# A change to a kernel

A Trainium2 kernel in raw Bass. Each change is traced through the code before it is run; then its result is given, and at the end why.

## The inputs

From the reference program:

~~~python
D_MODEL = 1024
BATCH = 1
SEQ = 512
DEPTH = 2
NSA_HEADS = 8
NSA_KV_HEADS = 2
NSA_GROUP = NSA_HEADS // NSA_KV_HEADS
HEAD_DIM = 64
ROPE_DIMS = HEAD_DIM // 4
ROPE_THETA = 500000.0
CMP_BLOCK = 32
CMP_STRIDE = 16
CMP_HIDDEN = 2 * HEAD_DIM
SLC_BLOCK = 64
SLC_TOPK = 16
WINDOW = 512
Q_BLOCK = 128
SLC_Q_CHUNK = 32
NSA_WIDTH = NSA_HEADS * HEAD_DIM
KV_WIDTH = NSA_KV_HEADS * HEAD_DIM
S5_WIDTH = 256
S5_GROUP_CH = 16
S5_GROUPS = S5_WIDTH // S5_GROUP_CH
S5_STATE = 64
N_BRANCHES = 2
N_EXPERT_GROUPS = 4
EXPERTS_PER_GROUP = 8
N_EXPERTS = N_EXPERT_GROUPS * EXPERTS_PER_GROUP
EXPERT_TOP_K = 2
EXPERT_FF = 512
MOE_BLOCK = 128
RMS_EPS = 1e-6
NEG_BIG = -1e30
IN_COLS = NSA_WIDTH + 6 * KV_WIDTH + 3 * NSA_HEADS + S5_WIDTH + N_BRANCHES * D_MODEL
kernel_name = 'hybrid_nsa_s5_hiermoe_trunk'
~~~

The reference program's inputs, by name, type and shape:

~~~text
x: float32 [1, 512, 1024]
positions: int32 [1, 512]
norm_mix: float32 [2, 1024]
norm_ffn: float32 [2, 1024]
w_in: float32 [2, 1024, 3608]
q_gain: float32 [2, 64]
k_gain: float32 [2, 64]
cmp_k_pos: float32 [2, 32, 64]
cmp_k_w1: float32 [2, 2048, 128]
cmp_k_w2: float32 [2, 128, 64]
cmp_v_pos: float32 [2, 32, 64]
cmp_v_w1: float32 [2, 2048, 128]
cmp_v_w2: float32 [2, 128, 64]
s5_a_re: float32 [2, 16, 64]
s5_a_im: float32 [2, 16, 64]
s5_log_dt: float32 [2, 16]
s5_b_re: float32 [2, 16, 64, 16]
s5_b_im: float32 [2, 16, 64, 16]
s5_c_re: float32 [2, 16, 16, 64]
s5_c_im: float32 [2, 16, 16, 64]
s5_d: float32 [2, 256]
s5_glu: float32 [2, 256, 512]
proj_nsa: float32 [2, 512, 1024]
proj_s5: float32 [2, 256, 1024]
w_out: float32 [2, 1024, 1024]
router_group: float32 [2, 1024, 4]
router_group_bias: float32 [2, 4]
router_expert: float32 [2, 1024, 32]
router_expert_bias: float32 [2, 32]
expert_gate: float32 [2, 32, 1024, 512]
expert_up: float32 [2, 32, 1024, 512]
expert_down: float32 [2, 32, 512, 1024]
~~~

## The kernel

This version passes the check below. Parts that the changes do not touch are left out, as marked.

~~~python
from contextlib import ExitStack
import itertools
import numpy as np
import concourse.bass as bass
from concourse import mybir
F32 = mybir.dt.float32
I32 = mybir.dt.int32
BF16 = mybir.dt.bfloat16
ALU = mybir.AluOpType
ACT = mybir.ActivationFunctionType
AX = mybir.AxisListType
P = 128
D = 1024
S = 512
NT = S // P
KD = D // P
DEPTH = 2
HEADS = 8
KVH = 2
GRP = HEADS // KVH
DH = 64
HALF = 8
NCMP = 31
CSTR = 16
CBLK = 32
NST = 8
# ... lines 27 to 29 left out
CH = 2 * SCH
NE = 32
FF = 512
KF = FF // P
CAP = 64
# ... lines 35 to 48 left out
GATES = [0, 1, 2, 3, 8, 9, 10, 11, 12, 13, 14, 15, 4, 5, 6, 7]
CHUNKS = ([("w_in", C_Q, KD, CW), ("w_in", C_Q + CW, KD, CW), ("w_in", C_KS, KD, CW), ("w_in", C_U, KD, CW),
           ("w_in", C_KC, KD, CW)]
          + [("w_in", C_GA + CW * (g // 2), KD, CW) for g in GATES[::2]]
# ... lines 53 to 55 left out
RING_AT = [0, 1, 2] + [3, 3] + [(c + 2) % NRING for c in range(5, len(CHUNKS))]
# ... lines 57 to 66 left out
FILL = [("gate", i) for i in GATES[:12]] + [("z", m) for m in range(4)] + [("gate", i) for i in GATES[12:]]
FIDX = {g: i for i, g in enumerate(FILL)}
FLEN = [KD if g[0] == "gate" else 2 for g in FILL]
# ... lines 70 to 77 left out
NEAR = [(t, half) for t in range(4) for half in range(2)]
NEAR_BANK = [4, 0, 6, 2]
def fill_steps():
    at = list(itertools.accumulate(x for n in FILL_AT for x in (n, 1)))
    ends = [sum(FLEN[:i + 1]) - FILL_AHEAD for i in range(len(FILL))]
# ... lines 83 to 85 left out
def fills_ending(step):
    return [i for i in range(FILLED, len(FILL)) if FILL_STEP[i] == step]
# ... lines 88 to 90 left out
def head_cols(i):
    return slice((NCMP + 1) * i, (NCMP + 1) * (i + 1))
# ... lines 93 to 96 left out
def trunk(nc, a, out):
    with ExitStack() as ctx:
        def sb(name, shape, dt=F32):
            return ctx.enter_context(nc.sbuf_tensor(name, shape, dt))
        sems = {"mix": [], "exp": []}
        def sem(name, part="mix"):
            s = ctx.enter_context(nc.semaphore(name))
            if part:
                sems[part].append(s)
            return s
        x = sb("x", [P, NT, D])
        h = sb("h", [P, NT, D])
        hT = sb("hT", [P, KD, S])
        raw = h
        mergedT = hT
        spare_slot = sb("spare_slot", [P, KD * FF])
        KB = 256
        arena = sb("arena", [P, 130 * KB])
        decay = sb("decay", [P, NST])
        def view(at_kb, *shape):
            n = int(np.prod(shape))
            v = arena[:, int(at_kb * KB):int(at_kb * KB) + n]
            names = "abcd"[:len(shape)]
            if len(shape) == 1:
                return v
            return v.rearrange(f"p ({' '.join(names)}) -> p {' '.join(names)}", **dict(zip(names, shape)))
        slots = [spare_slot] + [view(k, KD * FF) for k in (114, 0, 16, 32, 48)] + [h.rearrange("p t d -> p (t d)")]
        slots += [view(k, KD * FF) for k in (64, 80)] + [hT.rearrange("p k s -> p (k s)")]
        NSLOT = len(slots)
        BODY = 8
        LOADS = 6 * BODY
        KINDS = ("gate", "up", "down")
        def uses(s):
            return len(range(s, LOADS, NSLOT))
        def last_load(s):
            return s + NSLOT * (uses(s) - 1)
        def slot_of(i):
# ... lines 134 to 139 stand in the diff
        xg = view(96, KD, 2 * CAP)
        xrow = view(100, D + NROOT)
        hid = view(104.25, FF)
        actT = view(106.25, KF, P)
        yslot = view(110, D)
        ytok = [slots[8 + t // 2].rearrange("p (t k d) -> p t k d", t=2, k=2)[:, t % 2] for t in (2, 3, 0, 1)]
        share = spare_slot[:, 0:NT * P].rearrange("p (t c) -> p t c", t=NT)
        share_b = spare_slot[:, NT * P:2 * NT * P].rearrange("p (t c) -> p t c", t=NT)
        diag = spare_slot[:, 3 * NT * P:3 * NT * P + 2 * P].rearrange("p (k c) -> p k c", k=2)
        shareT = spare_slot[:, 2 * NT * P:3 * NT * P].rearrange("p (t c) -> p t c", t=NT)
        ring = [view(8 * i, KD * CW) for i in range(NRING)]
        gates = view(32, 16, S)
        qT = view(64, GRP, S)
        kT = view(72, 2, S)
        w_last = view(64, KD, CW + 24)
        k2 = view(76, 2, KVH + 1, S // 2)
        w1 = view(82, 2, 16, P)
        prob = view(76, 2, GRP, S)
        pT = view(92, 4, S)
        oT = view(100, GRP, S)
        lb = view(100, 2, NST, S5L, CH)
        qn = [view(126 + 2 * t, 512) for t in range(2)] + [view(100 + 2 * t, 512) for t in range(2)]
        s5x = view(100, 2, NST, S5J)
        s5in = view(32, 2, NST, P)
        s5out = view(40, 2, NST, S5L, CH)
        s5w = [view(48 + 4 * i, NST, S5J) for i in range(4)]
        c_rows = view(108, 2, 2, DH)
        kcraw, kcn = (view(108 + i / 2, P) for i in range(2))
        vcs = view(126, 2, P)
        kcT = view(127, KVH, NCMP + 1)
# ... lines 170 to 196 left out
        before = h[:, 2, 0:P]
# ... lines 198 to 251 left out
        y_rows = nc.dram_tensor("y_rows", (2 * S, D), F32, kind="Internal").ap()
        cnt = sb("cnt", [P, 13])
        rounds = sb("rounds", [P, 2], I32)
        bank = ctx.enter_context(nc.psum_tensor("bank", [P, 8, 512], F32))
# ... lines 256 to 266 left out
        exp_chain = sem("exp_chain", "exp")
# ... lines 268 to 297 left out
        fill_evac = sem("fill_evac")
# ... lines 299 to 325 left out
        xt_copied = sem("xt_copied")
        member_ready = sem("member_ready")
        slots_ready = sem("slots_ready")
        table_mm = sem("table_mm")
        table_ready = sem("table_ready", "exp")
        shares_ready = sem("shares_ready", "exp")
        shares_turned = sem("shares_turned", "exp")
        shares_copied = sem("shares_copied", "exp")
        y_blank = sem("y_blank", "exp")
        y_near = sem("y_near", "exp")
        diag_ready = sem("diag_ready", "exp")
        r_exp_in = sem("r_exp_in")
        r_exp = sem("r_exp")
        prefix_mm = sem("prefix_mm")
        rounds_ready = sem("rounds_ready", "exp")
        slot_in = [sem(f"slot_in{i}", "exp") for i in range(NSLOT)]
        gate_free = sem("gate_free", "exp")
        up_free = sem("up_free", "exp")
        down_free = sem("down_free", "exp")
        x_out = sem("x_out", "exp")
        slot_copied = sem("slot_copied", "exp")
        row_copied = sem("row_copied", "exp")
        yslot_free = sem("yslot_free", "exp")
        rows_in = sem("rows_in", "exp")
        xt_done = sem("xt_done", "exp")
        xg_ready = sem("xg_ready", "exp")
        silu_done = sem("silu_done", "exp")
        act_ready = sem("act_ready", "exp")
        at_done = sem("at_done", "exp")
        at_ready = sem("at_ready", "exp")
        y_ready = sem("y_ready", "exp")
        y_out = sem("y_out", "exp")
        half_done = sem("half_done", "exp")
        comb_step = sem("comb_step", "exp")
        y_tok = [sem(f"y_tok{i}", "exp") for i in range(NT)]
        act_chain = sem("act_chain")
        dve_chain = sem("dve_chain")
        N_POOL = 21
        N_IDENT = 9
        EMPTY = 4096
        N_ROUTE_IN = 16 * 6
        N_MIX_IN = 16 * (4 + 2 + 2 + 1)
        N_DVE_CONST = 5
        def last_use(c):
            if c < 3:
                return pj_done, GIDX[("tok", c + 2, NT - 1)] + 1
            if c < 5:
                return pj_done, GIDX[[("u", 1), ("vc", 0)][c - 3]] + 1
            if c < 13:
                return fill_done, FIDX[("gate", GATES[2 * (c - 5) + 1])] + 1
            return merge_mm, KD // 2 if c == 14 else KD
        class Chain:
            def __init__(self, eng, s):
                self.eng, self.s, self.n = eng, s, 0
            def __call__(self, ins):
                ins.then_inc(self.s, 1)
                self.n += 1
                return self.n
            def sync(self, n=None):
                self.eng.wait_ge(self.s, self.n if n is None else n)
            def do(self, ins):
                self(ins)
                self.sync()
        def wait_reg(eng, s, value):
            eng.wait_ge(s, value)
            eng.sem_inc(tick, 1)
# ... lines 392 to 404 left out
        def _(pool):
# ... lines 406 to 409 left out
            step(pool.iota(half_i, [[SCH, 2]], base=0, channel_multiplier=1))
# ... lines 411 to 415 left out
            step(pool.iota(row_i, [[2 * P, NT], [1, 2]], base=-EMPTY, channel_multiplier=2))
            step(pool.iota(iota_i, [[32, 4], [1, 8], [8, 4]], base=0, channel_multiplier=0))
            pool.wait_ge(pool_const, n[0])
            step(pool.affine_select(out=ident[:, :], in_=ident[:, :], compare_op=ALU.not_equal, fill=1.0,
                                    base=0, pattern=[[-1, P]], channel_multiplier=1))
            step(pool.affine_select(out=causal[:, :], in_=causal[:, :], compare_op=ALU.is_ge, fill=BIG,
                                    base=0, pattern=[[-1, P]], channel_multiplier=1))
            step(pool.affine_select(out=before[:, :], in_=before[:, :], compare_op=ALU.is_gt, fill=0.0,
                                    base=0, pattern=[[1, P]], channel_multiplier=-1))
            step(pool.affine_select(out=cmpmask[:, :, :], in_=cmpmask[:, :, :], compare_op=ALU.is_ge, fill=BIG,
                                    base=-(CBLK - 1), pattern=[[P, NT], [-CSTR, NCMP + 1]], channel_multiplier=1))
            step(pool.affine_select(out=some[:, :], in_=some[:, :], compare_op=ALU.is_ge, fill=0.0,
                                    base=-(CBLK - 1), pattern=[[0, 1]], channel_multiplier=1))
# ... lines 429 to 440 left out
            with pool.Fori(0, DEPTH) as l:
# ... lines 442 to 488 left out
                for s in sems["exp"]:
# ... lines 490 to 492 left out
        def _(sp):
            sp.dma_start(x[:, 0, :], a["x"][0][0:P, :]).then_inc(x_tile[0], 16)
            with sp.Fori(0, DEPTH) as l:
                def small(s, dst, src):
                    sp.dma_start(dst, src, allow_slow_non_contiguous=True).then_inc(s, 16)
                def weights(c):
                    name, col, k, n = CHUNKS[c]
                    if chunk_before(c) is not None:
                        sp.wait_ge(*last_use(chunk_before(c)))
                    dst = ring[RING_AT[c]].rearrange("p (k n) -> p k n", k=k)
                    if name == "proj_nsa":
                        src = lay(name, l)[:, col:col + n].rearrange("(j g d) n -> j d g n", j=KVH, g=GRP)
                        for j in range(KVH):
                            for g in range(GRP):
                                sp.dma_start(dst[DH * j:DH * j + DH, g, :], src[j, :, g, :]).then_inc(ring_in[RING_AT[c]], 16)
                    else:
                        src = lay(name, l)[:, col:col + n].rearrange("(k p) n -> p k n", p=P)
                        sp.dma_start(dst, src).then_inc(ring_in[RING_AT[c]], 16)
                enter(sp, mix_clear, l)
# ... lines 512 to 515 left out
                wait_reg(sp, pe_left, l + 1)
                sp.dma_start(w_last, lay("w_in", l)[:, C_KS + CW:C_KS + 2 * CW + 24].rearrange("(k p) n -> p k n", p=P))\
# ... lines 518 to 522 left out
                    small(s5_in, sa[DH * g:DH * g + DH, 2, :], dts[g:g + 1, :].broadcast_to([DH, NST]))
                for i, name in enumerate(("s5_b_re", "s5_b_im")):
                    small(s5_in, sbm[:, i, :, :], lay(name, l).rearrange("(t g) n c -> (g n) t c", g=2))
                for i, name in enumerate(("s5_c_re", "s5_c_im")):
                    small(s5_in, c_rows[:, i, :, :], lay(name, l).rearrange("(k g) c n -> k (g c) n", k=2).rearrange("k p n -> p k n"))
                small(s5_in, sd[0:CH, :], lay("s5_d", l).rearrange("(t c) -> c t", c=CH))
                small(head_in, q_gain[:, :], lay("q_gain", l).partition_broadcast(P))
                small(head_in, k_gain[:, :], lay("k_gain", l).partition_broadcast(P))
                weights(3)
                weights(4)
                for i, c in enumerate("kv"):
                    for m in range(0, CSTR, 8):
                        small(mix_in, w1[:, i, m:m + 8, :],
                              lay(f"cmp_{c}_w1", l).rearrange("(m p) n -> p m n", p=P)[:, m:m + 8, :])
                    small(mix_in, cpos[:, i, :], lay(f"cmp_{c}_pos", l).rearrange("(m e) d -> (e d) m", e=2))
                    small(mix_in, w2[:, i, :], lay(f"cmp_{c}_w2", l))
                small(route_in, g_ffn[:, :], lay("norm_ffn", l).rearrange("(p k) -> p k", p=P))
                small(route_in, w_r[:, :, 0:4], lay("router_group", l).rearrange("(k p) n -> p k n", p=P))
                small(route_in, w_r[:, :, 4:NR], lay("router_expert", l).rearrange("(k p) n -> p k n", p=P))
                small(route_in, b_r[:, 0:4], lay("router_group_bias", l).partition_broadcast(P))
                small(route_in, b_r[:, 4:NR], lay("router_expert_bias", l).partition_broadcast(P))
                small(route_in, g_route[:, :], lay("norm_ffn", l).rearrange("(k p) -> p k", p=P))
                small(mix_in, w_glu, lay("s5_glu", l).rearrange("(k p) n -> p k n", p=P))
                enter(sp, exp_clear, l)
                rows = y_rows.rearrange("(s k) d -> s k d", k=2)
                for k in range(2):
                    sp.dma_start(rows[:, k, :], a["x"][0]).then_inc(y_blank, 16)
                for c in range(5, len(CHUNKS)):
                    weights(c)
                def load(i, pair, last=False):
                    w = a["expert_" + KINDS[i % 6 // 2]]
# ... lines 554 to 560 stand in the diff
                    d.then_inc(slot_in[i % LOADS % NSLOT], 16)
                def freed(i):
                    return {"gate": gate_free, "up": up_free}[KINDS[i % 6 // 2]]
                sp.wait_ge(o_evac, 8)
                for c in range(2):
                    cols = slice(512 * c, 512 * c + 512)
                    sp.dma_start(w_o[:, c], lay("w_out", l)[:, cols].rearrange("(k p) n -> p k n", p=P))\
                      .then_inc(w_o_in[c], 16)
                sp.wait_ge(sT_ready, 2)
                for i in range(2):
                    load(i, 0)
                sp.wait_ge(merged, KD)
                for i in range(2, 7):
                    load(i, i // 6)
                sp.wait_ge(out_mm, 2 * NT - 1)
                load(7, 1)
                sp.wait_ge(out_mm, 2 * NT)
                leave(sp, left_mix)
                sp.wait_ge(x_out, 32 * NT)
                load(8, 1)
                sp.wait_ge(rows_in, 16)
                load(9, 1)
                sp.wait_ge(rounds_ready, 1)
                nb = sp.value_load(rounds[0:1, 0:1], min_val=1, max_val=MAXR)
                earlier = sp.value_load(rounds[0:1, 1:2], min_val=0, max_val=PAIRS * (MAXR - 1))
                def refill(j, base, pair, last=False):
                    i = j % LOADS
                    prev = last_load(i) if j >= LOADS else j - NSLOT
                    if KINDS[prev % 6 // 2] == "down":
                        wait_reg(sp, down_free, base + (prev // 6 + 1))
                    else:
                        done = prev % 2 + 1 if by_halves(prev, last) else 2
                        wait_reg(sp, freed(prev), base * 2 + (prev // 6 * 2 + done))
                    load(i, pair, last)
                with sp.Fori(0, nb * (PAIRS // BODY) - 1) as q:
                    for j in range(NSLOT, LOADS + NSLOT):
                        refill(j, q * BODY, (q * BODY + j // 6) % PAIRS)
                for j in range(NSLOT, LOADS):
                    refill(j, earlier + (PAIRS - BODY), PAIRS - BODY + j // 6, True)
                wait_reg(sp, up_free, earlier * 2 + 2 * (PAIRS - 1))
                wait_reg(sp, y_out, earlier * 16 + 16 * (PAIRS - 1))
                for t in range(NT):
                    sp.dma_start(ytok[t], y_rows[2 * P * t:2 * P * t + 2 * P, :].rearrange("(p k) d -> p k d", k=2))\
                      .then_inc(y_tok[t], 16)
                wait_reg(sp, gate_free, earlier * 2 + 2 * PAIRS)
                leave(sp, left_exp)
            for t in range(NT):
                sp.wait_ge(x_tile[t], 16 * (DEPTH + 1))
                sp.dma_start(out[0][P * t:P * t + P, :], x[:, t, :]).then_inc(out_sem, 16)
            sp.wait_ge(out_sem, 16 * NT)
# ... lines 611 to 614 left out
        def _(pe):
# ... lines 616 to 628 left out
            def mm(dst, pairs, tap=None):
                for i, (w, m) in enumerate(pairs):
                    r = pe.matmul(dst, w, m, start=(i == 0), stop=(i == len(pairs) - 1))
                    if tap is not None and i >= len(pairs) - 4:
# ... lines 633 to 635 left out
            def fill(n):
                for left in range(n, 0, -1):
                    i, k = filled
                    if i == len(FILL):
                        return
                    kind, m = FILL[i]
                    if k == 0 and i:
                        pe.wait_ge(fill_evac, i)
                    if kind == "gate":
                        w = chunk(5 + GATES.index(m) // 2)
# ... lines 646 to 649 left out
                    last = k == FLEN[i] - 1
                    r = pe.matmul(bank[:, FB, :], lhs, rhs, start=(k == 0), stop=last)
                    if last:
                        r.then_inc(fill_done, 1)
                    filled[:] = [i + 1, 0] if last else [i, k + 1]
                return 0
            def group(g, tap=None):
# ... lines 657 to 666 left out
                elif kind in ("kc", "vc"):
# ... lines 668 to 670 left out
                elif kind == "tok" and g[1] == 5:
                    pe.wait_ge(last_in, 16)
                    r = mm(b[:, 0:CW + 24], [(hT[:, k, P * g[2]:P * g[2] + P], w_last[:, k, :]) for k in range(KD)])
                elif kind == "tok":
                    w = chunk(g[1] - 2)
                    r = mm(b[:, 0:CW], [(hT[:, k, P * g[2]:P * g[2] + P], w[:, k, :]) for k in range(KD)], tap)
                elif kind == "hid":
# ... lines 678 to 692 left out
                elif kind == "cmp":
# ... lines 694 to 703 left out
                elif kind == "tq":
# ... lines 705 to 708 left out
                elif kind == "tk":
# ... lines 710 to 713 left out
                elif kind == "tkc":
# ... lines 715 to 717 left out
            def s5_step(g):
# ... lines 719 to 726 left out
                elif kind == "s5l":
# ... lines 728 to 735 left out
                elif kind == "s5k":
# ... lines 737 to 745 left out
                elif kind == "s5v":
# ... lines 747 to 756 left out
                else:
                    pe.wait_ge(states_ready, 2)
                    for k, i in [(s // S5L, s % S5L) for s in range(g[1], g[2])]:
                        cols = slice(S5J * i, S5J * i + S5J)
                        for part in range(3):
                            for j in range(4):
                                t = 4 * k + j
                                w = toep[:, t, i, :] if part == 0 else s5out[:, part - 1, t, i, :]
                                m = us5[:, t, :] if part == 0 else s5x[:, part - 1, t, :]
                                r = pe.matmul(bank[CH * j:CH * j + CH, S5B + k, cols], w, m,
                                              start=(part == 0), stop=(part == 2))
                            if i == S5L - 1 and part == 2:
                                r.then_inc(y_done, 1)
                            if part < 2 or i % 2 == 0:
                                fill(1)
            def scores(n):
# ... lines 773 to 784 left out
                for i in range(4):
                    g, j = 2 * gp + i // 2, i % 2
                    pe.wait_ge(exp_done, 4 * n if UNITS[n - 1][2] == CMPB and i == 0 else 4 * (n - 1) + i + 1)
                    rows = slice(DH * j, DH * j + DH)
                    pe.matmul(bank[:, i, 0:nk], qT[rows, g, P * qt:P * qt + P], keys[rows, :], start=True, stop=False)
# ... lines 790 to 873 left out
            def prefix(t):
                pe.wait_ge(member_ready, t + 1)
                dst = bank[:, 6 + t % 2, 64:64 + NE]
                for i in range(t):
                    pe.matmul(dst, ones_h[:, :], member[:, i, :], start=(i == 0), stop=False)
                r = pe.matmul(dst, before_h[:, :], member[:, t, :], start=(t == 0), stop=True)
# ... lines 880 to 903 left out
                        logits(t - 1, 1)
                    out_part(t, 0, 6, KD)
                    out_part(t, 1, 0, 3)
                    if t:
                        prefix(t - 1)
                    if t == NT - 1:
                        out_part(t, 1, 3, 5)
                        turn_x(t, 0)
                        out_part(t, 1, 5, KD - 1)
                        logits(t, 0)
                        out_part(t, 1, KD - 1, KD)
                    else:
                        out_part(t, 1, 3, KD)
                    if t:
                        tabulate(t - 1)
                t = NT - 1
                turn_x(t, 1)
                logits(t, 1)
                keep_at_work(KEEP[0])
                prefix(t)
                keep_at_work(KEEP[1])
                tabulate(t)
                keep_at_work(KEEP[2])
            def experts(l):
                def turn_rows():
                    for k in range(KD):
                        r = pe.transpose(bank[:, k // 4, P * (k % 4):P * (k % 4) + P],
                                         xrow[:, k:D:KD], ident[:, :])
                        if k % 4 == 3:
                            r.then_inc(xt_done, 1)
# ... lines 934 to 941 stand in the diff
                            w = slot_of(first + e)[:, k, cols] if half is None else half_of(first + half)[:, e, k % (n // 2), cols]
                            r = pe.matmul(dst[CAP * e:CAP * e + CAP, :], moving[:, k, CAP * e:CAP * e + CAP], w,
                                          start=(k == 0), stop=(k == n - 1))
# ... lines 945 to 962 stand in the diff
                    if last:
                        pe.wait_ge(shares_ready, 1)
                        for t in range(NT):
                            r = pe.transpose(bank[:, 7, P * t:P * t + P], share[:, t, :], ident[:, :])
                        r.then_inc(shares_turned, 1)
                        keep_turning(1)
                    else:
                        wait_reg(pe, rows_in, it * 16 + 32)
                        turn_rows()
                    wait_reg(pe, act_ready, it + 1)
                    for f in range(KF):
                        r = pe.transpose(bank[:, 6, P * f:P * f + P], hid[:, f:FF:KF], ident[:, :])
                    r.then_inc(at_done, 1)
# ... lines 976 to 988 stand in the diff
                turn_rows()
                pe.wait_ge(rounds_ready, 1)
                nb = pe.value_load(rounds[0:1, 0:1], min_val=1, max_val=MAXR)
                earlier = pe.value_load(rounds[0:1, 1:2], min_val=0, max_val=PAIRS * (MAXR - 1))
                with pe.Fori(0, nb * (PAIRS // BODY) - 1) as q:
                    for pp in range(BODY):
                        pair(pp, q * BODY, False)
                for pp in range(BODY):
                    pair(pp, earlier + (PAIRS - BODY), pp == BODY - 1)
                pe.wait_ge(shares_copied, 1)
                for t, half in NEAR:
                    by_products = l == DEPTH - 1 and t == NT - 1
                    if t == 0:
                        wait_reg(pe, y_ready, earlier * 2 + (2 * PAIRS + 1 + half))
                    r = pe.matmul(bank[:, NEAR_BANK[t] + half, :], shareT[:, t, :], yslot[:, 512 * half:512 * half + 512],
                                  start=True, stop=not by_products)
                    if by_products:
                        pe.wait_ge(y_tok[t], 16)
                        pe.wait_ge(diag_ready, 2)
                        for k in range(2):
                            r = pe.matmul(bank[:, NEAR_BANK[t] + half, :], diag[:, k, :],
                                          ytok[t][:, k, 512 * half:512 * half + 512], start=False, stop=(k == 1))
                    r.then_inc(y_near, 1)
                    if l + 1 < DEPTH and (t, half) == NEAR[-2]:
                        enter(pe, mix_clear, l + 1)
                        turn(0)
            pe.wait_ge(pool_const, N_IDENT)
            pe.wait_ge(dve_const, 1)
            for i in range(4):
                pe.matmul(bank[:, 3, :], ident[:, :], bbw.rearrange("p i t c -> p (i t c)"), start=True, stop=True)
# ... lines 1019 to 1021 left out
            for l in range(DEPTH):
# ... lines 1023 to 1037 left out
                group(("u", 0))
                group(("u", 1))
                s5_step(("s5c", 0))
                for c in range(2, 6):
                    group(("tok", c, 2))
                group(("kc", 0))
                s5_step(("s5l", 0))
                group(("vc", 0), tap=0)
                group(("tok", 2, 3), tap=4)
                for c in range(3, 6):
                    group(("tok", c, 3))
                s5_step(("s5v", 0))
                for t in range(NT):
                    group(("tq", t))
                    group(("tk", t))
                    fill(1)
                group(("hid", 0))
                s5_step(("s5y", 0, 1))
                group(("cmp", 0))
                group(("cmp", 1))
                s5_step(("s5y", 1, S5L))
                group(("tkc", 0))
                s5_step(("s5y", S5L, 2 * S5L))
                assert filled == [FILLED, FILL_AHEAD % KD]
                pe.wait_ge(pj_evac, len(GROUPS))
                pe.wait_ge(gelu_done, 1)
                scores(0)
                for n in range(len(UNITS)):
                    fill(FILL_AT[n])
                    if n + 1 < len(UNITS):
# ... lines 1068 to 1074 stand in the diff
                leave(pe, left_mix)
                enter(pe, exp_clear, l)
                experts(l)
                leave(pe, left_exp)
                pe.sem_inc(pe_left, 1)
        @block.scalar
        def _(act):
            def square(l, t):
                act.wait_ge(x_tile[t], 16 * (l + 1))
                if t:
                    act.wait_ge(norm["mix", "sums"], t)
                act.activation(squares, x[:, t, :], ACT.Square, accum_out=stat[:, 0, t:t + 1])\
                   .then_inc(norm["mix", "sums"], 1)
            def root(t):
                act.wait_ge(norm["mix", "mean"], t + 1)
                act.activation(stat[:, 2, t:t + 1], stat[:, 1, t:t + 1], ACT.Sqrt).then_inc(norm["mix", "root"], 1)
            def ffn_square(t, c):
                act.wait_ge(x_mixed, 2 * t + c + 1)
                act.activation(junk, x[:, t, 512 * c:512 * c + 512], ACT.Square, accum_out=halves[:, c, t:t + 1])\
                   .then_inc(norm["ffn", "sums"], 1)
            def ffn_norm(t):
                ffn_square(t, 0)
                for c in range(2 if t < NT - 1 else 1):
                    act.wait_ge(xt_turned, 2 * t + c + 1)
                    if t >= 2:
                        act.wait_ge(logit_mm, t - 1)
                    act.activation(xT[:, t % 2, 4 * c:4 * c + 4, :].rearrange("p k t -> p (k t)"), bank[:, 4 + c, :], ACT.Copy)\
                       .then_inc(xt_copied, 1)
                act.wait_ge(norm["ffn", "sums"], 2 * t + 1)
                ffn_square(t, 1)
# ... lines 1105 to 1109 left out
            def evac(g):
# ... lines 1111 to 1119 left out
                elif kind in ("kc", "vc"):
                    o = 1 if kind == "vc" else 0
                    for hh in range(KVH):
                        rows = slice(DH * hh, DH * hh + DH)
                        for e in range(2):
                            r = act.activation(k2[DH * e:DH * e + DH, o, hh, :], b[rows, e:S:2], ACT.Copy)
                elif kind == "tok":
# ... lines 1127 to 1129 left out
                elif kind == "hid":
# ... lines 1131 to 1134 left out
                elif kind == "cmp":
# ... lines 1136 to 1142 left out
                elif kind == "tq":
                    r = act.activation(qT[:, :, P * g[1]:P * g[1] + P], b.rearrange("p (g t) -> p g t", g=GRP), ACT.Copy,
                                       scale=-SCALE)
                elif kind == "tk":
                    r = act.activation(kT[:, :, P * g[1]:P * g[1] + P],
                                       b[:, 0:2 * P].rearrange("p (g t) -> p g t", g=2), ACT.Copy)
                elif kind == "tkc":
                    for hh in range(KVH):
                        rows = slice(DH * hh, DH * hh + DH)
                        r = act.activation(kcT[rows, hh, 0:NCMP], b[rows, 0:NCMP], ACT.Copy)
                r.then_inc(pj_evac, 1)
            def qk_roots(t):
                cols = slice(16 * t, 16 * t + 16) if t < NT else slice(64, 66)
                act.wait_ge(qk_mean, t + 1)
                act.activation(qstat[:, 2, cols], qstat[:, 1, cols], ACT.Sqrt).then_inc(qk_root, 1)
            def evac_fill(i):
                act.wait_ge(fill_done, i + 1)
                kind, m = FILL[i]
                if kind == "gate":
                    r = act.activation(gates[:, m, :], bank[:, FB, :], ACT.Tanh, scale=0.5)
                elif m < 2:
# ... lines 1164 to 1166 left out
                r.then_inc(fill_evac, 1)
# ... lines 1168 to 1175 left out
            def exp(n, i):
# ... lines 1177 to 1209 left out
            for l in range(DEPTH):
# ... lines 1211 to 1266 left out
                for i in range(4):
                    exp(0, i)
                for n in range(len(UNITS)):
# ... lines 1270 to 1274 left out
                    for i in range(4):
                        if n + 1 < len(UNITS):
                            exp(n + 1, i)
# ... lines 1278 to 1295 left out
                with act.Fori(0, nb * PAIRS) as it:
# ... lines 1297 to 1299 left out
                    act.activation(actT.rearrange("p a b -> p (a b)"), bank[:, 6, :], ACT.Copy).then_inc(at_ready, 1)
# ... lines 1301 to 1307 left out
        def _(dve):
# ... lines 1309 to 1315 left out
            def reduce_angle(link, src, k, sin_in, cos_in, last):
                link.do(TS(k, src, 1.0 / TWO_PI, ROUND, ALU.mult, ALU.add))
                link.do(TS(k, k, ROUND, None, ALU.subtract))
                link.do(STT(sin_in, k, -PI_1, src, ALU.mult, ALU.add))
# ... lines 1320 to 1324 left out
                TS(cos_in, cos_in, PI_MAX, -PI_MAX, ALU.min, ALU.max).then_inc(last, 1)
                TS(sin_in, sin_in, PI_MAX, -PI_MAX, ALU.min, ALU.max).then_inc(last, 1)
# ... lines 1327 to 1350 left out
            def scale_tile(t):
                col = slice(t, t + 1)
# ... lines 1353 to 1365 left out
            for l in range(DEPTH):
# ... lines 1367 to 1403 left out
                for i, op in ((0, ALU.subtract), (1, ALU.add)):
                    for g in range(2):
                        rows = slice(DH * g, DH * g + DH)
                        link(TT(bbw[rows, i, :, SCH * g:SCH * g + SCH], bbt[rows, 2 * i, :, :], bbt[rows, 2 * i + 1, :, :], op))
# ... lines 1408 to 1440 left out
                def sums_qk(t):
                    if t < NT:
                        rows, cols, width, src = slice(0, P), slice(16 * t, 16 * t + 16), D, raw[:, t, :]
                        dve.wait_ge(pj_evac, GIDX[("tok", 5, t)] + 1)
                    else:
                        rows, cols, width, src = slice(0, NCMP), slice(64, 66), P, kcraw[0:NCMP, :]
                        dve.wait_ge(pj_evac, GIDX[("cmp", 0)] + 1)
                    do(TT(sq[rows, 0:width], src, src, ALU.mult))
                    do(dve.tensor_reduce(qstat[rows, 0, cols], sq[rows, 0:width].rearrange("p (n d) -> p n d", d=DH),
                                         AX.X, ALU.add))
                    TS(qstat[:, 1, cols], qstat[:, 0, cols], 1.0 / DH, EPS, ALU.mult, ALU.add).then_inc(qk_mean, 1)
                    dve.wait_ge(qk_root, t + 1)
                    do(dve.reciprocal(qstat[:, 0, cols], qstat[:, 2, cols]))
                def turned(x, rows, col, slot):
                    n = int(np.prod(x.shape[1:-1]))
                    x1, x2 = x[..., 0:HALF], x[..., HALF:2 * HALF]
                    tab = [y[rows, col, :] for y in (cost, sint)]
# ... lines 1458 to 1460 left out
                    tmp = [rtmp[rows, i, slot:slot + n, :] for i in range(4)]
# ... lines 1462 to 1464 left out
                def rope(parts, rows, col):
                    parts = [turned(x, rows, col, slot) for x, slot in parts]
                    for x1, x2, c, s, tmp in parts:
# ... lines 1468 to 1470 left out
                    for x1, x2, c, s, tmp in parts:
# ... lines 1472 to 1474 left out
                def norm_qk(t):
# ... lines 1476 to 1486 left out
                    rope([(Q, 0), (K, 8)], slice(0, P), t)
# ... lines 1488 to 1523 left out
                def place_taps():
                    dve.wait_ge(taps_done, 1)
                    for i in range(S5L):
                        for b in range(i, S5L):
                            d = b - i
                            dst = toep[CH * (S5L - 1 - i):CH * (S5L - i), :, b, :]
                            src = bank[CH * d:CH * d + CH, S5B, 0:NST * CH].rearrange("p (t c) -> p t c", t=NST)
                            r = TT(dst, src, dmat[0:CH], ALU.add) if d == 0 else dve.tensor_copy(dst, src)
                            r.then_inc(taps_ready, 1)
                def double(k, src):
                    link(TT(v(T1), ts(src), ts(src), ALU.mult))
                    do(STT(ts(k), tc(src), 2.0, ts(src), ALU.mult, ALU.mult))
# ... lines 1536 to 1585 left out
                rope([(K3, 0)], slice(0, NCMP), NT)
# ... lines 1587 to 1589 left out
                def gate_s5():
                    dve.wait_ge(fill_evac, FIDX[("z", 3)] + 1)
# ... lines 1592 to 1609 left out
                    s = rscale[:, n % 2, :]
                    dve.wait_ge(exp_done, 4 * n + 4)
                    do(dve.reciprocal(s, rsum[:, n % 2, :]))
                    gv = gsig[:, qt, :].rearrange("p (j g b) -> p g j b", j=KVH, g=GRP)[:, 2 * gp:2 * gp + 2, :, br]
                    do(TT(s.rearrange("p (g j) -> p g j", g=2), s.rearrange("p (g j) -> p g j", g=2), gv, ALU.mult))
                    if br == CMPB and qt == 0:
                        do(TS(s, s, some[:, 0:1], None, ALU.mult))
                    if br == CMPB:
                        pr = prob[:, n % 2, 0, 0:P].rearrange("p (i c) -> p i c", i=4)
                        TT(pr, pr, bc(s, NCMP + 1), ALU.mult).then_inc(p_ready, 4)
                        return
                    for i in range(4):
                        pr = prob[:, n % 2, i, 0:nk]
                        TS(pr, pr, s[:, i:i + 1], None, ALU.mult).then_inc(p_ready, 1)
                def evac_prob(n, kt):
                    c = first_tr(n) + kt
                    dve.wait_ge(tr_done, c + 1)
                    if c >= 4:
                        dve.wait_ge(pv_done, c - 3)
                    dve.tensor_copy(pT[:, c % 4, :], bank[:, 5, :]).then_inc(evac_dve, 1)
                for i in range(4):
                    maximum(0, i)
                for n in range(len(UNITS)):
                    weigh(n)
                    for i in range(4):
                        if n + 1 < len(UNITS):
                            maximum(n + 1, i)
                        if i % 2 and key_tiles(UNITS[n]) > i:
                            evac_prob(n, i)
                    if n == GATE_S5_AT:
# ... lines 1640 to 1645 stand in the diff
                    TT(mergedT[:, m, :], gates[:, m, :], gates[:, 8 + m, :], ALU.add).then_inc(merged, 1)
                V = lambda i: rs[:, i, :]
                FIRST, RANK, ROUND_, PAIR, B_, A_, H64, T0_, T1_ = range(9)
                def mix_in_x(t, c):
                    dve.wait_ge(out_mm, 2 * t + c + 1)
                    xv = x[:, t, 512 * c:512 * c + 512]
                    STT(xv, bank[:, c, :], 0.5, xv, ALU.mult, ALU.add).then_inc(x_mixed, 1)
                def rstd(t):
                    dve.wait_ge(norm["ffn", "sums"], 2 * t + 2)
                    do(TT(stat[:, 1, t:t + 1], halves[:, 0, t:t + 1], halves[:, 1, t:t + 1], ALU.add))
                    TS(stat[:, 1, t:t + 1], stat[:, 1, t:t + 1], 1.0 / D, EPS, ALU.mult, ALU.add).then_inc(norm["ffn", "mean"], 1)
                    dve.wait_ge(norm["ffn", "root"], t + 1)
                    dve.reciprocal(row_root[:, t, :], stat[:, 2, t:t + 1].broadcast_to([P, NROOT])).then_inc(norm["ffn", "rstd"], 1)
                    dve.wait_ge(norm["ffn", "rstd"], t + 1)
                def choose(t):
                    L = lg[:, t, :]
                    g4 = lambda ap: ap.rearrange("p (g e) -> p g e", g=4)
                    dve.wait_ge(logit_mm, t + 1)
                    do(STT(L, bank[:, 6 + t % 2, 0:NR], row_root[:, t, 0:1], b_r[:, :], ALU.mult, ALU.add))
                    def first_max(src, n, top, first):
                        do(dve.tensor_reduce(top, src, AX.X, ALU.max))
                        do(STT(rt[:, 4, 0:n], src, top, desc[:, 0:n], ALU.is_equal, ALU.mult))
                        do(dve.tensor_reduce(first, rt[:, 4, 0:n], AX.X, ALU.max))
                    first_max(L[:, 0:4], 4, rs[:, 0, t:t + 1], rs[:, 1, t:t + 1])
                    do(TS(rt[:, 0, 0:4], desc[:, 0:4], rs[:, 1, t:t + 1], 1.0, ALU.is_equal, ALU.subtract))
                    do(STT(g4(rt[:, 1, :]), bc(rt[:, 0, 0:4], 8), BIG, g4(L[:, 4:NR]), ALU.mult, ALU.add))
                    tops, first = rt[:, 6, 0:8], [place[:, FIRST, t, k:k + 1] for k in range(2)]
                    do(dve.max(tops, rt[:, 1, :]))
                    for k in range(2):
                        n = link(STT(rt[:, 4 + k, :], rt[:, 1, :], tops[:, k:k + 1], desc[:, :], ALU.is_equal, ALU.mult))
                    link(dve.tensor_copy(rs[:, 2:4, t], tops[:, 0:2]))
                    link.sync(n)
                    do(dve.tensor_reduce(first[0], rt[:, 4, :], AX.X, ALU.max))
                    n = link(STT(rt[:, 5, :], desc[:, :], first[0], rt[:, 5, :], ALU.not_equal, ALU.mult))
                    link(TS(rt[:, 2, :], desc[:, :], first[0], None, ALU.is_equal))
                    link.sync(n)
                    do(dve.tensor_reduce(first[1], rt[:, 5, :], AX.X, ALU.max))
                    do(TS(rt[:, 3, :], desc[:, :], first[1], None, ALU.is_equal))
# ... lines 1684 to 1765 left out
                def gain_rows(q):
                    TT(xg[:, 4 * q:4 * q + 4, :], bank[:, q, :].rearrange("p (k c) -> p k c", k=4),
# ... lines 1768 to 1787 left out
                for t in range(NT):
                    for k, dst in enumerate((share, share_b)):
                        late(TS(dst[:, t, :], iota_f[:, :], place[:, B_, t, k:k + 1], w_near[:, t, k:k + 1],
# ... lines 1791 to 1797 left out
                def add_far(t, *ks):
                    for k in ks or range(2):
# ... lines 1800 to 1863 left out
~~~

## The check

Each version is built for the chip and then run in the instruction-level simulator with its race detector on. The run must end, and the outputs must be finite and agree with the reference within bounds. A version can fail by a data race, a semaphore race, a deadlock, NaN or inf, wrong values, a read of memory that it has not written, or a refusal by the build. The simulator fills memory that was never written with NaN and refuses most reads of bytes that still belong to an earlier tile. The race detector takes semaphore waits and drains, with what follows from them, as order. Queue order serves between TensorE's matmuls and transposes, except in the row-tile case below; on another engine it does not order a compute instruction's write after an earlier compute instruction's read, whatever the distance. It also counts as data races, when nothing orders them, two engines on one PSUM bank and 32-partition quadrant, reads included; two matmuls from different row tiles of one tiling mode into one bank and quadrant; and two Pool instructions in which different Q7 cores both read or both write the same 16 partitions, the cores being counted from each operand's start partition. A wait on an engine's compute instruction covers its earlier compute instructions. Most reads of SBUF or PSUM bytes last written under another tensor's name are refused, padding included.

## Change 1, to the kernel above

~~~diff
--- before.py
+++ after.py
@@ -134,6 +134,8 @@
             return slots[i % LOADS % NSLOT].rearrange("p (k n) -> p k n", k=KF if KINDS[i % 6 // 2] == "down" else KD)
         def by_halves(i, last):
             return i < 2 or (last and i >= LOADS - 4)
+        def by_quarters(i, last):
+            return last and i in (LOADS - 3, LOADS - 1)
         def half_of(i):
             return slot_of(i).rearrange("p (e k) n -> p e k n", e=2)
         squares = view(100, D)
@@ -554,7 +556,11 @@
                     if by_halves(i % LOADS, last):
                         n = KD * FF // 2
                         src = w[bass.ds(l * NE + 2 * pair, 2), :, :].rearrange("o (p k) n -> p o (k n)", p=P)
-                        d = sp.dma_start(half_of(i).rearrange("p e k n -> p e (k n)"), src[:, :, n * (i % 2):n * (i % 2) + n])
+                        dst, src = half_of(i).rearrange("p e k n -> p e (k n)"), src[:, :, n * (i % 2):n * (i % 2) + n]
+                        if by_quarters(i % LOADS, last):
+                            sp.dma_start(dst[:, :, 0:n // 2], src[:, :, 0:n // 2]).then_inc(slot_in[i % LOADS % NSLOT], 16)
+                            dst, src = dst[:, :, n // 2:n], src[:, :, n // 2:n]
+                        d = sp.dma_start(dst, src)
                     else:
                         src = w[bass.ds(l * NE + 2 * pair + i % 2, 1), :, :]
                         d = sp.dma_start(slot_of(i), src.rearrange("o (p k) n -> p (o k) n", p=P))
@@ -934,8 +940,8 @@
                 def keep_turning(n):
                     for i in range(n):
                         pe.matmul(bank[:, i % 2, 0:CW], ident[:, :], w_r.rearrange("p k n -> p (k n)")[:, 0:CW], start=True, stop=True)
-                def both(dst, moving, first, cols, n, half=None, second_half=None):
-                    for k in range(n) if half is None else range(n // 2 * half, n // 2 * half + n // 2):
+                def both(dst, moving, first, cols, ks, n, half=None, second_half=None):
+                    for k in ks:
                         if k == n // 2 and second_half is not None:
                             wait_reg(pe, xg_ready, second_half)
                         for e in range(2):
@@ -945,18 +951,23 @@
                     return r
                 def pair(pp, base, last):
                     it = base + pp
-                    def landed(*loads):
+                    def landed(*loads, part=0):
                         for i in loads:
                             s = i % NSLOT
-                            wait_reg(pe, slot_in[s], base * (16 * uses(s) // BODY) + 16 * (i // NSLOT + 1))
+                            wait_reg(pe, slot_in[s], base * (16 * uses(s) // BODY) + 16 * (i // NSLOT + 1 + part))
                     def matrix(dst, first, free, second_half=None):
                         if by_halves(first, last):
                             for half in range(2):
-                                landed(first + half)
-                                both(dst, xg, first, slice(0, FF), KD, half, second_half).then_inc(free, 1)
+                                parts = 2 if by_quarters(first + half, last) else 1
+                                for part in range(parts):
+                                    landed(first + half, part=part)
+                                    n = KD // 2 // parts
+                                    k = KD // 2 * half + n * part
+                                    r = both(dst, xg, first, slice(0, FF), range(k, k + n), KD, half, second_half)
+                                r.then_inc(free, 1)
                         else:
                             landed(first, first + 1)
-                            both(dst, xg, first, slice(0, FF), KD, None, second_half).then_inc(free, 2)
+                            both(dst, xg, first, slice(0, FF), range(KD), KD, None, second_half).then_inc(free, 2)
                     wait_reg(pe, xg_ready, it * 3 + 2)
                     matrix(bank[:, 2, :], 6 * pp, gate_free, it * 3 + 4)
                     matrix(bank[:, 3, :], 6 * pp + 2, up_free)
@@ -976,13 +987,17 @@
                     if last:
                         keep_turning(3)
                     wait_reg(pe, at_ready, it + 1)
-                    for rows in range(2) if last else (None,):
-                        landed(*((6 * pp + 4, 6 * pp + 5) if rows is None else (6 * pp + 4 + rows,)))
+                    steps = [(0, range(0, 2)), (1, range(2, 3)), (1, range(3, 4))] if last else [(None, range(KF))]
+                    for rows, ks in steps:
+                        if rows is None:
+                            landed(6 * pp + 4, 6 * pp + 5)
+                        else:
+                            landed(6 * pp + 4 + rows, part=max(ks[0] - 2, 0))
                         for half in range(2):
-                            if rows != 1:
+                            if ks[0] == 0:
                                 wait_reg(pe, y_ready, it * 2 + (1 + half))
-                            r = both(bank[:, 4 + half, :], actT, 6 * pp + 4, slice(512 * half, 512 * half + 512), KF, rows)
-                            if half == 0 and rows != 0:
+                            r = both(bank[:, 4 + half, :], actT, 6 * pp + 4, slice(512 * half, 512 * half + 512), ks, KF, rows)
+                            if half == 0 and ks[-1] == KF - 1:
                                 r.then_inc(half_done, 1)
                     r.then_inc(down_free, 1)
                 pe.wait_ge(rows_in, 16)
@@ -1068,7 +1083,6 @@
                         scores(n + 1)
                     values(n)
                 fill(FLEN[0] * len(FILL))
-                pe.wait_ge(fill_evac, len(FILL))
                 pe.wait_ge(sT_ready, 2)
                 merge()
                 project_out_and_route()
@@ -1640,6 +1654,8 @@
                         gate_s5()
                 for m in range(KD):
                     dve.wait_ge(merge_mm, m + 1)
+                    if m == GATES[-2]:
+                        dve.wait_ge(fill_evac, len(FILL))
                     o = 2 * (m % 2)
                     link(STT(gates[:, m, :], gates[:, m, :], 1.0, bank[:, o, :], ALU.add, ALU.mult))
                     do(STT(gates[:, 8 + m, :], gates[:, 8 + m, :], 1.0, bank[:, o + 1, :], ALU.add, ALU.mult))
~~~

### Trace

1. The diff, in order.
   - `by_quarters`: true for loads 45 and 47 when `last` (`LOADS` = 48).
   - `load`: for those loads, two DMAs on SP's queue, each adding 16 to the same `slot_in[i % LOADS % NSLOT]`.
   - `both`: takes the k range `ks` as an argument.
   - `landed`: gains `part`, adding 16 to the wanted value per part. `matrix` runs two parts for a quartered half.
   - Down projection: `steps` replaces the loop over rows; touches banks 4 and 5, `y_ready`, `half_done`, `down_free`.
   - PE loses `pe.wait_ge(fill_evac, len(FILL))` before `merge()`.
   - DVE gains that wait at `m == GATES[-2]`.

2. Which loads are quartered? `KINDS[45 % 6 // 2]` is index 1, "up", with 45 % 2 = 1, its second half. `KINDS[47 % 6 // 2]` is index 2, "down", again the second half. With ten entries in `slots`, load 45 uses slot 5 and load 47 slot 7. Both satisfy `i >= LOADS - 4`, so the branch is entered only from the last refill loop, which passes `True`.

3. Do the bytes match what the matmuls read? `half_of` splits a 4096-float slot into e = 2 blocks of n = 2048 floats. The quarters are floats 0..1023 and 1024..2047 of each block.
   - For up, a k row is 512 floats, so a quarter is two rows. `matrix` at half 1 has n = 4 // 2 = 2, with ranges 4..5 and 6..7; `k % (n // 2)` in `both`, with n = KD, gives 0,1 then 2,3. This agrees.
   - For down, a k row is 1024 floats, one per quarter. Steps `(1, range(2, 3))` and `(1, range(3, 4))` index `k % 2` = 0 and 1. This agrees.
   The sources are cut identically, so the values are right if the waits hold.

4. Are accumulation flags and counts preserved? `start=(k == 0)` and `stop=(k == n - 1)` still come from the full n, so each bank and column tile opens once and closes once. In `matrix`, `r.then_inc(free, 1)` stays outside the part loop, so `up_free` still gains 2 per pair. In the down steps, `ks[0] == 0` keeps one `y_ready` wait per half; `half == 0 and ks[-1] == KF - 1` fires `half_done` once; `down_free` follows once. For `range(KF)` both conditions hold, as the former None case required. No count drifts.

5. Can the removed PE wait expose an unevacuated gate? The last four fills are gates 4, 5, 6, 7, indices 16 to 19. PE executes `if k == 0 and i: pe.wait_ge(fill_evac, i)` before fill 19, so gates 4, 5 and 6 are evacuated before PE reaches `merge()`. DVE reads gate m only after `merge_mm >= m + 1`. At m = 0 it reads gates 0 and 8, at m = 4 gates 4 and 12, all covered through PE. Gate 7 is read at m = 7, after the DVE wait for 20 taken at m = 6. ACT's evacuation needs only `fill_done`, so the new wait cannot close a cycle.

6. Does that removal open a PSUM conflict? The last evacuation reads bank `FB`, which may now overlap `merge()`. DVE reads merge results from banks `o` and `o + 1`, 0 to 3. Fills interleave with scores, which write `bank[:, i]` for i in 0..3, so `FB` is outside those. The definitions of `FB` and `merge()` are left out; no printed line puts merge on `FB`. DVE writes `mergedT`, the same tensor as `hT`, after `merge_mm`; the Trainium skill's TensorE page states that matmuls complete in program order, so fill reads of `hT` are finished by then.

7. What values do the quarter waits take? `uses(5)` = 5 (loads 5, 15, 25, 35, 45), and `uses(7)` = 5. Taking base as 0 for the first body, before load 45 the semaphore `slot_in[5]` stands at 64. The two quarter DMAs take it to 96. PE waits `16 * (45 // 10 + 1 + 0)` = 80 for part 0 and 96 for part 1. For load 47, `slot_in[7]` has the same 64, then waits of 80 and 96. A larger base adds a constant to both. Nothing loads these slots afterwards in the layer, so later counts are unharmed.

8. Is the wait for 80 met only by the first quarter? SP runs `sp.dma_start(dst[:, :, 0:n // 2], ...).then_inc(slot_in[...], 16)` and then `d = sp.dma_start(dst, src)` with `d.then_inc(slot_in[...], 16)`. Between the two there is no wait on SP; `refill` waited only for the slot to be free before `load`. Both are in flight together on one semaphore. The Trainium skill's DMA page says a DMA's 16 is the sum of +1s from engines that finish independently, that completion is not FIFO per issuing engine, and that with two DMAs in flight on one semaphore a wait for the first can be filled by the second's early completions.

9. Does another line shield that wait? From 64, eight increments from the first quarter and eight from the second give 80 while part of the first has not landed. PE then executes the k = 4, 5 matmuls on slot 5 without any other wait. Load 47 repeats this with k = 2 on slot 7. The waits for 96 are sound, because they need all 32 increments. The other printed split transfers use one semaphore per awaited piece (`x_tile[t]`, `w_o_in[c]`, `y_tok[t]`), so this intermediate wait is a new kind here.

10. Is the fault met on every run? The last body runs in each layer, so load 45 is issued as two DMAs every time, and PE always takes the wait for 80. The ambiguity is in the program's structure and does not depend on timing.

11. Weighing: indexing, PSUM groups, counts and the moved `fill_evac` wait hold on the printed lines. The first fault is the part 0 wait on `slot_in[5]`, which increments of two unordered DMAs can meet; the same occurs on `slot_in[7]`. A data race on the slot bytes would follow from it, but the semaphore itself is the direct object. The forecast is a semaphore race; a pass would remain only if transfers of one queue counted as completing in order.

Verdict before the run: it fails with a semaphore race (chance of passing: 13 in 100).

### Result

The version failed with a semaphore race.

~~~text
SemaphoreRace: PE (I-4713) waits for semaphore $203 slot_in5 >= 160, which can be met by SP (I-1238) (incremented it to 160) and also by SP (I-1243) (incremented it to 176): on hardware the wait may pass after either.
~~~

## Trying a fix

Steps 8 and 9 found this. On `slot_in5`, eight pairs bring 128 and load 45 starts at 144; its first quarter is SP I-1238 (to 160), its second I-1243 (to 176), and PE I-4713 waits for 160. Load 47 repeats it on `slot_in[7]`; each first quarter needs its own semaphore.

~~~diff
--- before.py
+++ after.py
@@ -342,4 +342,5 @@
         rounds_ready = sem("rounds_ready", "exp")
         slot_in = [sem(f"slot_in{i}", "exp") for i in range(NSLOT)]
+        quarter_in = {i % NSLOT: sem(f"quarter_in{i % NSLOT}", "exp") for i in (LOADS - 3, LOADS - 1)}
         gate_free = sem("gate_free", "exp")
         up_free = sem("up_free", "exp")
@@ -559,5 +560,5 @@
                         dst, src = half_of(i).rearrange("p e k n -> p e (k n)"), src[:, :, n * (i % 2):n * (i % 2) + n]
                         if by_quarters(i % LOADS, last):
-                            sp.dma_start(dst[:, :, 0:n // 2], src[:, :, 0:n // 2]).then_inc(slot_in[i % LOADS % NSLOT], 16)
+                            sp.dma_start(dst[:, :, 0:n // 2], src[:, :, 0:n // 2]).then_inc(quarter_in[i % LOADS % NSLOT], 16)
                             dst, src = dst[:, :, n // 2:n], src[:, :, n // 2:n]
                         d = sp.dma_start(dst, src)
@@ -955,5 +956,8 @@
                         for i in loads:
                             s = i % NSLOT
-                            wait_reg(pe, slot_in[s], base * (16 * uses(s) // BODY) + 16 * (i // NSLOT + 1 + part))
+                            if by_quarters(i, last) and part == 0:
+                                pe.wait_ge(quarter_in[s], 16)
+                            else:
+                                wait_reg(pe, slot_in[s], base * (16 * uses(s) // BODY) + 16 * (i // NSLOT + 1))
                     def matrix(dst, first, free, second_half=None):
                         if by_halves(first, last):
~~~

Each quarter now has a semaphore that no other DMA in flight increments. PE waits for both before their matmuls, and `slot_in` returns to 16 per load. The two new semaphores join `sems["exp"]`, so the clear for each layer should restart them at 0. The risks are the number of semaphores, 256 on the core, of which some are reserved, with `slot_in5` already at $203, left-out code that depends on that list, and a fault around the moved `fill_evac` wait that the first one hid. Chance of passing: 84 in 100.

The patched version passed the check.

The run confirms that the first quarters' own semaphores remove the race; the patched version was not run on a chip. The patch cures the fault on `slot_in[5]` and `slot_in[7]` and gives up no overlap, only two more semaphores. No run tested the `slot_in[7]` half alone. The try's "eight pairs bring 128" is false: `base * (16 * uses(s) // BODY)` with base 8 gives 80, and loads 5, 15, 25 and 35 add 64, which makes 144.

## Why change 1 failed

A wait must not be satisfiable by increments that it does not count, and those are safe when they are ordered after the wait or after the increments that it counts. The first half of the rule comes from the message and the DMA page of the Trainium skill. Before the change each load was one DMA on its slot's semaphore, and for each load after the first ten `refill` issued it only after PE had finished with the slot's previous load.

On a chip PE could read stale weights: the DMA page reports stale reads when two DMAs in flight share a semaphore. This kernel was not run on one.

The trace in hindsight. The forecast was right, and by the real cause. Step 8 decided it, with step 9 showing that nothing shields the wait.

Step 7 is false in taking base as 0 for a quartered load, and so in "before load 45 the semaphore `slot_in[5]` stands at 64": quartering happens only in the last body, whose base is `earlier + (PAIRS - BODY)`, and the run's numbers fit base 8, not 0. Its waits of 80 and 96 are each 80 too low for that body. Steps 8 and 9 carry the same offset, as in "From 64"; the mechanism is unaffected.

Step 6 rested on the left-out `FB` and `merge()`. The patched version keeps the moved `fill_evac` wait, so the simulator accepted it. No second fault was named.

To carry over. When one DMA is split into two on the same semaphore, check whether any wait asks for the count between them; if one does, the two pieces need different semaphores, unless the second is issued only after the first has landed or after that wait has passed.
